# A change to a kernel

A Trainium2 kernel in Tile. Each change is traced through the code before it is run; then its result is given, and at the end why.

## The inputs

From the reference program:

~~~python
D_MODEL = 1024
BATCH = 1
SEQ = 1024
DEPTH = 1
GLA_HEADS = 4
GLA_DK = D_MODEL // 2 // GLA_HEADS
GLA_DV = D_MODEL // GLA_HEADS
GLA_RANK = 16
GLA_GATE_NORM = 16.0
GDN_HEADS = 8
GDN_DK = D_MODEL // GDN_HEADS
GDN_DV = D_MODEL // GDN_HEADS
CONV_K = 4
CHUNK = 64
D_FF = 4 * D_MODEL
EPS = 1e-6
GLA_QK = GLA_HEADS * GLA_DK
GLA_V = GLA_HEADS * GLA_DV
GDN_QK = GDN_HEADS * GDN_DK
GDN_V = GDN_HEADS * GDN_DV
GDN_CONV_DIM = 2 * GDN_QK + GDN_V
IN_WIDTHS = (GLA_QK, GLA_QK, GLA_V, GLA_V, GLA_RANK,
             GDN_CONV_DIM, GDN_V, GDN_HEADS, GDN_HEADS,
             D_MODEL, D_MODEL)
IN_DIM = 2 * GLA_QK + 2 * GLA_V + GLA_RANK + GDN_CONV_DIM + GDN_V + 2 * GDN_HEADS + 2 * D_MODEL
kernel_name = 'hybrid_gla_gdn_gated_merge_block'
_drawn_inputs = setup_inputs
def setup_inputs(seed: int = 0) -> dict:
    key = jax.random.key(seed)
    ks = jax.random.split(key, 24)
    L, D = DEPTH, D_MODEL
    f32 = jnp.float32
    def nrm(k, shape, scale):
        return jax.random.normal(k, shape, f32) * scale
    def gain(k, n):
        return 1.0 + 0.02 * jax.random.normal(k, (L, n), f32)
    dt = jnp.exp(jax.random.uniform(ks[13], (L, GDN_HEADS), f32, np.log(1e-3), np.log(1e-1)))
    return {
        'x': jax.random.normal(ks[0], (BATCH, SEQ, D), f32),
        'c': jax.random.normal(ks[1], (BATCH, D), f32),
        'ada_w': nrm(ks[2], (L, D, 6 * D), D ** -0.5),
        'ada_b': nrm(ks[3], (L, 6 * D), 0.02),
        'pre_mix_w': gain(ks[4], D),
        'post_mix_w': gain(ks[5], D),
        'pre_mlp_w': gain(ks[6], D),
        'post_mlp_w': gain(ks[7], D),
        'w_in': nrm(ks[8], (L, D, IN_DIM), D ** -0.5),
        'gla_w_lr': nrm(ks[9], (L, GLA_RANK, GLA_QK), GLA_RANK ** -0.5),
        'gla_b_lr': nrm(ks[10], (L, GLA_QK), 0.1),
        'gla_onorm_w': gain(ks[11], GLA_DV),
        'gdn_conv_w': nrm(ks[12], (L, CONV_K, GDN_CONV_DIM), CONV_K ** -0.5),
        'gdn_a_log': jnp.log(jax.random.uniform(ks[14], (L, GDN_HEADS), f32, 1.0, 16.0)),
        'gdn_dt_bias': dt + jnp.log(-jnp.expm1(-dt)),
        'gdn_onorm_w': gain(ks[15], GDN_DV),
        'w_branch_gla': nrm(ks[16], (L, GLA_V, D), GLA_V ** -0.5),
        'w_branch_gdn': nrm(ks[17], (L, GDN_V, D), GDN_V ** -0.5),
        'w_out': nrm(ks[18], (L, D, D), D ** -0.5),
        'mlp_w1': nrm(ks[19], (L, D, D_FF), D ** -0.5),
        'mlp_w2': nrm(ks[20], (L, D_FF, D), D_FF ** -0.5),
    }
def setup_inputs(seed=0):
    import zlib
    import numpy as np
    out = dict(_drawn_inputs(seed))
    spreads = {}
    factors = {'pre_mix_w': 3.241,
     'post_mix_w': 4.996,
     'pre_mlp_w': 19.06,
     'post_mlp_w': 24.034,
     'gla_onorm_w': 31.208,
     'gdn_onorm_w': 32.409,
     'gla_b_lr': 3.012}
    for name, (base, spread) in spreads.items():
        noise = np.random.default_rng([zlib.crc32(name.encode()), seed]).standard_normal(out[name].shape)
        drawn = base * np.exp(spread * noise) if base else spread * noise
        out[name] = __import__('jax').numpy.asarray(drawn.astype(out[name].dtype))
    for name, factor in factors.items():
        out[name] = (out[name] * factor).astype(out[name].dtype)
    return out
~~~

## The kernel

This version passes the check below. Parts that the changes do not touch are left out, as marked.

~~~python
from contextlib import ExitStack, nullcontext
import concourse.bass as bass
import concourse.tile as tile
from concourse import mybir
from concourse.masks import make_identity
from concourse._compat import with_exitstack
F32 = mybir.dt.float32
F32R = mybir.dt.float32r
I32 = mybir.dt.int32
U32 = mybir.dt.uint32
AF = mybir.ActivationFunctionType
ALU = mybir.AluOpType
PSUM = bass.MemoryType.PSUM
DRAM = bass.MemoryType.DRAM
D = 1024
S = 1024
NT = 8
EPS = 1e-6
C_AQ, C_AK, C_AV, C_AG, C_LR = 0, 512, 1024, 2048, 3072
C_DQ, C_DK, C_DV, C_DG, C_BETA, C_DA, C_MA, C_MD = 3088, 4112, 5136, 6160, 7184, 7192, 7200, 8224
N4, NWT, NHD, NSL = 30, 8, 4, 2
class InOrder:
    def __init__(self, tc, engine):
        self.tc, self.engine, self.strict, self.last = tc, engine, False, None
    def __getattr__(self, name):
        fn = getattr(self.engine, name)
        if not self.strict:
            return fn
        def call(*args, **kw):
            with self.tc.issue_after(self.last) if self.last else nullcontext():
                r = fn(*args, **kw)
            self.last = r.ins
            return r
        return call
@with_exitstack
def block_kernel(ctx: ExitStack, tc: tile.TileContext, x, c, ada_w, ada_b, pre_mix_w, post_mix_w,
# ... lines 37 to 42 left out
    cp = ctx.enter_context(tc.tile_pool(name="cp", bufs=1))
    sm = ctx.enter_context(tc.tile_pool(name="sm", bufs=3))
    w4 = ctx.enter_context(tc.tile_pool(name="w4", bufs=1))
    rp = ctx.enter_context(tc.tile_pool(name="rp", bufs=2))
    pm = ctx.enter_context(tc.tile_pool(name="pm", bufs=2, space=PSUM))
    pa = ctx.enter_context(tc.tile_pool(name="pa", bufs=4, space=PSUM))
    dr = ctx.enter_context(tc.tile_pool(name="dr", bufs=1, space=DRAM))
    V, A, G, T = engines = [InOrder(tc, e) for e in (nc.vector, nc.scalar, nc.gpsimd, nc.tensor)]
    DMA, ST = nc.sync, nc.scalar
    uid, last = [0], {}
    def nm(p):
        uid[0] += 1
        return f"{p}{uid[0]}"
    tag_bufs = {"w4": N4, "wt": NWT, "hd": NHD, "sl": NSL}
    def t4(shape=(128, 1024), dt=F32, p="t", tag="w4"):
        return w4.tile(list(shape), dt, tag=tag, name=nm(p), bufs=tag_bufs[tag])
    def pmt():
        return pm.tile([128, 1024], F32, tag="pm", name=nm("pm"))
    def pat(shape=(128, 512)):
        return pa.tile(list(shape), F32, tag="pa", name=nm("pa"))
    def dump(name, src, dst=None):
        if dbg and name in dbg:
            DMA.dma_start(dbg[name] if dst is None else dst(dbg[name]), src)
    def rsqrt(v, n):
        if n == 64:
            r, t = t4((128, n), p="rs"), t4((128, n), p="rt")
        else:
            r, t = small(n, "rs"), small(n, "rt")
        V.tensor_scalar(t.bitcast(I32), v.bitcast(I32), 1, None, ALU.logical_shift_right)
        V.tensor_scalar(r.bitcast(I32), t.bitcast(I32), -1.0, float(0x5F3759DF), ALU.mult, ALU.add)
        V.tensor_scalar(v, v, -0.5, None, ALU.mult)
        for _ in range(3):
            if n == 1:
                V.scalar_tensor_tensor(t, r, r, v, ALU.mult, ALU.mult)
            else:
                V.tensor_mul(t, r, r)
                V.tensor_mul(t, t, v)
            last["rs"] = V.scalar_tensor_tensor(r, t, 1.5, r, ALU.add, ALU.mult).ins
        return r
    def small(n, p="s", bufs=3, dt=F32):
        return sm.tile([128, n], dt, tag=f"{p}{n}", name=nm(p), bufs=bufs)
    def silu_half(y):
        t = t4(p="si")
        A.activation(t, y, AF.Tanh)
        V.scalar_tensor_tensor(y, t, 1.0, y, ALU.add, ALU.mult)
        return y
    def silu_twice(ps):
        t = t4(p="si")
        A.activation(t, ps, AF.Tanh, scale=0.5)
        for h_ in (slice(0, 512), slice(512, 1024)):
            last["ev"] = V.scalar_tensor_tensor(t[:, h_], t[:, h_], 1.0, ps[:, h_], ALU.add, ALU.mult).ins
        return t
    def sigmoid(dst, src, eng):
        A.activation(dst, src, AF.Tanh, scale=0.5)
        eng.tensor_scalar(dst, dst, 0.5, 0.5, ALU.mult, ALU.add)
# ... lines 98 to 112 left out
        for dst, src in smalls[2 * i:2 * i + 2]:
            with tc.issue_after(last["ld"]):
                last["ld"] = DMA.dma_start(dst, src).ins
    ident = cp.tile([128, 128], F32, name="ident")
    make_identity(nc, ident)
    onesR = cp.tile([128, 128], F32R, name="onesR")
# ... lines 119 to 122 left out
    raw_lba = rp.tile([128, 8, 32], F32, tag="raw", name=nm("raw"))
    vcol = cp.tile([128, 79], F32, name="vcol")
    ccol = cp.tile([128, 96], F32, name="ccol")
    def ada_acc(acc, off, col0, n=256):
        raw = rp.tile([128, 8, n], F32, tag="raw", name=nm("araw"))
        DMA.dma_start(raw, ada_w[:, col0:col0 + n].rearrange("(k p) c -> p k c", p=128))
        a = acc[:, off:off + n]
        V.tensor_scalar(a, raw[:, 0, :], sc[:, 0:1], None, ALU.mult)
        for k in range(1, 8):
            V.scalar_tensor_tensor(a, raw[:, k, :], sc[:, k:k + 1], a, ALU.mult, ALU.add)
    sh1 = cp.tile([128, 8], F32, name="sh1")
    am1 = cp.tile([128, 8], F32, name="am1")
    sh2 = cp.tile([128, 8], F32, name="sh2")
    am2 = cp.tile([128, 8], F32, name="am2")
    bm1 = cp.tile([128, 8], F32, name="bm1")
    def load_w(w, c0, n=256):
        raw = rp.tile([128, 8, n], F32, tag="raw", name=nm("raw"))
        last["dma"] = DMA.dma_start(raw, w[:, c0:c0 + n].rearrange("(k p) c -> p k c", p=128)).ins
        return raw
    for e in engines:
        e.strict = True
    ssq = cp.tile([128, 8], F32, name="ssq")
    sc = cp.tile([128, 8], F32, name="sc")
    sct = cp.tile([128, 8], F32, name="sct")
    def x_norm(g):
        for i in (2 * g, 2 * g + 1):
            A.activation(t4(p="jk"), xs[i], AF.Square, accum_out=ssq[:, i:i + 1])
        v = small(2, "xv")
        V.tensor_scalar(v, ssq[:, 2 * g:2 * g + 2], 1.0 / D, EPS, ALU.mult, ALU.add)
        r = rsqrt(v, 2)
        for i in range(2):
            (V if i and g == 3 else G).tensor_scalar(xs[2 * g + i], xs[2 * g + i], r[:, i:i + 1], 1.0, ALU.mult, ALU.mult)
    x_norm(0)
    ps = pat()
    T.transpose(ps[:, :79], vt, ident[:79, :79])
    T.transpose(ps[:, 128:224], cvt, ident[:96, :96])
    V.tensor_copy(vcol, ps[:, :79])
    V.tensor_scalar(ccol, ps[:, 128:224], 0.5, None, ALU.mult)
# ... lines 161 to 170 left out
    def ada_load(p):
        for kp in range(4):
            r_ = araw[(p, kp)] = t4((128, 2, 2, 256), p="araw", tag=("hd" if p == 0 else ("sl", "wt")[kp // 2] if p == 1 else "w4"))
            for s_ in range(2):
                with tc.issue_after(last["ld"]):
                    last["ld"] = DMA.dma_start(
                        r_[:, :, s_, :], ada_w[kp * 256:(kp + 1) * 256, s_ * 1024 + p * 256:s_ * 1024 + (p + 1) * 256]
                        .rearrange("(k p) c -> p k c", p=128)).ins
# ... lines 179 to 185 left out
    KPE = (0, 2, 2, 1)
    WARM = 14
    accs, pcol = {}, {}
    def ada_pe(p):
        pcol[p] = [pat()[:, 0:1] for _ in range(4)]
        for k in range(KPE[p]):
            for i, o_ in enumerate(pcol[p]):
                T.matmul(o_, araw[(p, k // 2)][:, k % 2, i // 2, (i % 2) * 128:(i % 2 + 1) * 128], sc[:, k:k + 1],
                         start=(k == 0), stop=False)
# ... lines 195 to 211 left out
    xT = [t4(p="xT") for _ in range(8)]
    banks = [pat() for _ in range(4)]
    for _ in range(2):
        ps = pmt()
        banks += [ps[:, 0:512], ps[:, 512:1024]]
    for i in range(4):
        for d in range(8):
            T.transpose(banks[d][:, i * 128:(i + 1) * 128], xs[i][:, d * 128:(d + 1) * 128], ident)
    for d in range(8):
        A.copy(xT[d][:, :512], banks[d])
    ada_part(0)
    for d0 in (0, 4):
        banks = [pat() for _ in range(4)]
        for i in range(4):
            for d in range(4):
                T.transpose(banks[d][:, i * 128:(i + 1) * 128], xs[4 + i][:, (d0 + d) * 128:(d0 + d + 1) * 128], ident)
        for d in range(4):
            if d0 and d % 2:
                V.tensor_copy(xT[d0 + d][:, 512:], banks[d])
            else:
                A.copy(xT[d0 + d][:, 512:], banks[d])
    ada_load(2)
    ada_load(3)
    hH, hL, hs = [None] * 8, [None] * 8, [None] * 8
    def ada_fin(p):
        if p == 0:
            ps = pat()
            pcol[p] = [ps[:, i:i + 1] for i in range(4)]
        for i, o_ in enumerate(pcol[p]):
            T.matmul(o_, accs[p][:, i // 2, (i % 2) * 128:(i % 2 + 1) * 128], ones[:, 0:1], start=(KPE[p] == 0), stop=True)
        for i, o_ in enumerate(pcol[p]):
            d = slice(2 * p + i % 2, 2 * p + i % 2 + 1)
            if i < 2:
                V.tensor_tensor(sh1[:, d], o_, adab[:, d], ALU.add)
            else:
                V.scalar_tensor_tensor(am1[:, d], o_, premix[:, d], bm1[:, d], ALU.mult, ALU.add)
    def modulate(p):
        def h(E, dst, d):
            if E is A:
                A.activation(dst, xT[d], AF.Identity, scale=am1[:, d:d + 1], bias=sh1[:, d:d + 1])
            else:
                E.tensor_scalar(dst, xT[d], am1[:, d:d + 1], sh1[:, d:d + 1], ALU.mult, ALU.add)
        d0, d1 = 2 * p, 2 * p + 1
        for d in (d0, d1):
            hH[d], hL[d], hs[d] = t4(dt=F32R, p="hH"), t4(dt=F32R, p="hL"), t4(p="h")
            h(A, hH[d], d)
        for d in (d1, d0) if p < 3 else (d0, d1):
# ... lines 259 to 262 left out
    def rhs_full(H, L):
        def get(k, hf, lo):
            t = L[k] if lo else H[k]
            return t[:, hf * 512:(hf + 1) * 512]
        return get
    h_rhs = rhs_full(hH, hL)
    clock = [0]
    agenda = []
    def at(dt, fn):
        agenda.append((clock[0] + dt, len(agenda) + uid[0] * 100000, fn))
        agenda.sort(key=lambda e: e[:2])
        uid[0] += 1
    def run_due():
        while agenda and agenda[0][0] <= clock[0]:
            fn = agenda.pop(0)[2]
            with tc.issue_after(last["pe"]):
                fn()
    def tick():
        clock[0] += 1
        run_due()
    def flush():
        while agenda:
            tick()
    def conv_w_tile(raw_ap, shape, tag="wt", E=G):
        wH = t4(shape, F32R, "wH", tag)
        wL = t4(shape, F32R, "wL", tag)
        A.copy(wH, raw_ap)
        E.tensor_tensor(wL, raw_ap, wH.bitcast(F32), ALU.subtract)
        return wH, wL
    def load_raw(w, c0, n=256):
        return raws0.pop(c0, None) or load_w(w, c0, n)
    def mm3(ps_ap, wh, wl, xh, xl, first, end):
        T.matmul(ps_ap, wh, xh, start=first, stop=False)
        T.matmul(ps_ap, wh, xl, start=False, stop=False)
        last["pe"] = T.matmul(ps_ap, wl, xh, start=False, stop=end).ins
    def dense_k(ps, wH, wL, rhs, k):
        for (wt, lo) in ((wH, 0), (wH, 1), (wL, 0)):
            for hf in range(2):
                last["pe"] = T.matmul(ps[:, hf * 512:(hf + 1) * 512], wt[:, k, :], rhs(k, hf, lo),
                                      start=(k == 0 and wt is wH and lo == 0), stop=(k == 7 and wt is wL)).ins
# ... lines 303 to 309 left out
    def splits():
        for w, c0, n, kt in plan:
            raw = load_raw(w, c0, n)
            if kt == 4:
                yield [conv_w_tile(raw[:, 4 * i:4 * i + 4, :], (128, 4, 256)) for i in range(2)]
            else:
                for i in range(n // 128):
                    yield conv_w_tile(raw[:, :, i * 128:(i + 1) * 128], (128, 8, 128))
        yield None
    ahead = [splits(), None]
    def next_w():
        cur = ahead[1] or next(ahead[0])
        ahead[1] = next(ahead[0])
        return cur
    def dense_b(rhs):
        wH, wL = next_w()
        ps = pmt()
        for k in range(8):
            dense_k(ps, wH, wL, rhs, k)
            tick()
        return ps
    def dense_n(n, rhs):
        for _ in range(n):
            yield dense_b(rhs)
    def first_tiles():
        wS = t4((128, 8, 64), F32R, "wS", "wt")
        A.copy(wS[:, :, 0:32], raw_lba)
        G.tensor_tensor(wS[:, :, 32:64], raw_lba, wS[:, :, 0:32].bitcast(F32), ALU.subtract)
        raw = load_raw(w_in, C_DK)
        wH, wL = [t4((128, 8, 128), F32R, "w0", "wt") for _ in range(2)]
        A.copy(wH, raw)
        pl, pk = pmt(), pmt()
        def mm(k, lo, parts="lk"):
            for part in parts:
                for hf in range(2):
                    hs_ = slice(hf * 512, (hf + 1) * 512)
                    st, sp, r_ = k == 0 and lo == 0, k == 7 and lo == 1, h_rhs(k, hf, lo)
                    if part == "l":
                        T.matmul(pl[:64, hs_], wS[:, k, :], r_, start=st, stop=sp)
                        continue
                    last["pe"] = T.matmul(pk[:, hs_], wH[:, k, :], r_, start=st, stop=False).ins
                    if lo:
                        last["pe"] = T.matmul(pk[:, hs_], wL[:, k, :], h_rhs(k, hf, 0), start=False, stop=sp).ins
        ada_fin(0)
        warm = pat()
        for _ in range(WARM):
            T.transpose(warm[:, :128], ident, ident)
        ada_pe(1)
        ada_part(1)
# ... lines 359 to 384 left out
        sb2 = t4((64, 1024), p="lb2")
        A.copy(sb2, pl[0:64, :])
        V.tensor_copy(sb[0:32], sb2[32:64])
        V.tensor_add(sb[0:32], sb[0:32], sb2[0:32])
# ... lines 389 to 391 left out
    ba_d = dr.tile([2, 8, 1024], F32, name="ba_d")
    gc_d = dr.tile([8, 1024], F32, name="gc_d")
    be_d = dr.tile([8, 1024], F32, name="be_d")
    dec_d = dr.tile([64], F32, name="dec_d")
    betaC = cp.tile([128, 64], F32, name="betaC")
    rbC = cp.tile([128, 64], F32, name="rbC")
    nbrC = cp.tile([128, 64], F32, name="nbrC")
    gcC = cp.tile([128, 64], F32, name="gcC")
    ksC = cp.tile([128, 64], F32, name="ksC")
    beC = cp.tile([128, 64], F32, name="beC")
    decB = cp.tile([128, 64], F32, name="decB")
    def gates_small(sb):
        ST.dma_start(ba_d[0], sb[16:24, :])
        ST.dma_start(ba_d[1], sb[24:32, :])
        with tc.issue_after(last["ev"]):
            V.tensor_copy(lrS[0:32], sb[0:32])
# ... lines 408 to 415 left out
        def sb64(p):
            used[0] += 1
            return tmp64[:, used[0] - 1, :]
        bt, at = sb64("bt"), sb64("at")
        DMA.dma_start(bt, ba_d[0].rearrange("h (t q) -> (h t) q", q=128))
        DMA.dma_start(at, ba_d[1].rearrange("h (t q) -> (h t) q", q=128))
        al = cp.tile([64, 1], F32, name="al")
        dtb = cp.tile([64, 1], F32, name="dtb")
# ... lines 424 to 433 left out
        A.activation(e, e, AF.Exp, scale=-1.0)
# ... lines 435 to 449 left out
        dec = cp.tile([64, 1], F32, name="dec")
        A.activation(dec, gc[:, 127:128], AF.Exp)
        with nc.allow_non_contiguous_dma(reason="tiny"):
            ST.dma_start(dec_d.rearrange("(r u) -> r u", u=1), dec)
        ST.dma_start(gc_d.rearrange("h (t q) -> (h t) q", q=128), gc)
        DMA.dma_start(decB, dec_d.partition_broadcast(128))
        ps = pat()
        for i, src in enumerate((beta, gc, kse)):
            T.transpose(ps[:, i * 64:(i + 1) * 64], src, ident[:64, :64])
        V.tensor_copy(betaC, ps[:, 0:64])
        V.tensor_copy(gcC, ps[:, 64:128])
        V.tensor_copy(ksC, ps[:, 128:192])
        A.activation(beC, gcC, AF.Exp)
        dump("beta", beta)
        dump("gc", gc)
        yield
    kT_d = [dr.tile([128, 1024], F32, name=f"kT_d{h}") for h in range(8)]
    kt_d = [dr.tile([128, 1024], F32, name=f"kt_d{h}") for h in range(8)]
    a21_d = [dr.tile([64, 8, 64], F32, name=f"a21_d{h}") for h in range(8)]
    X_d = dr.tile([128, 64, 64], F32, name="X_d")
    U_d = dr.tile([128, 64, 64], F32, name="U_d")
    def conv(ps, ct):
        y = t4(p="cv")
        A.activation(y, ps, AF.Copy, scale=ccol[:, 3 * 24 + ct:3 * 24 + ct + 1])
        for s in (1, 2, 3):
            last["ev"] = V.scalar_tensor_tensor(y[:, s:], ps[:, :S - s], ccol[:, (3 - s) * 24 + ct:(3 - s) * 24 + ct + 1],
                                                y[:, s:], ALU.mult, ALU.add).ins
        return y
    def r3(t, n=8):
        return t.rearrange("p (t q) -> p t q", t=n)
    def colb(col, n, q=128):
        return col.unsqueeze(2).to_broadcast([col.shape[0], n, q])
    ssK = cp.tile([128, 64], F32, name="ssK")
    quad = cp.tile([128, 4, 32], F32, name="quad")
    for a in range(0, 128, 32):
        V.tensor_copy(quad[a:a + 32], ident[a:a + 32, a:a + 32].unsqueeze(1).to_broadcast([32, 4, 32]))
    QT = 18
    def token_sums(sq, dst, dt, add=0.0):
        z = {}
        def part(hf):
            if not hf:
                z["t"], z["r"] = t4(p="sqt"), small(32, "sqr", 2)
            h_ = slice(hf * 512, (hf + 1) * 512)
            V.transpose(z["t"][:, h_], sq[:, h_])
            V.reduce_sum(z["r"][:, hf * 16:(hf + 1) * 16], r3(z["t"][:, h_], 16), axis=mybir.AxisListType.X)
        def total():
            ps = pat()
            T.matmul(ps[:, 0:32], quad.rearrange("p a b -> p (a b)"), z["r"], start=True, stop=True)
            for c in range(4):
                V.tensor_scalar(dst[32 * c:32 * c + 32], ps[32 * c:32 * c + 32, 0:32].rearrange("p (t c) -> p c t", c=4)[:, c],
                                add, None, ALU.add)
        at(dt, lambda: part(0))
        at(dt + 1, lambda: part(1))
        at(dt + 6, total)
    def gdn_k(h, ps, dt):
        k = silu_half(conv(ps, 8 + h))
        ktok = t4(p="ktok")
        def tr(hf):
            pt = pat()
            for i in range(4):
                T.transpose(pt[:, i * 128:(i + 1) * 128], k[:, (hf * 4 + i) * 128:(hf * 4 + i + 1) * 128], ident)
            for i in range(4):
                j = hf * 4 + i
                A.activation(ktok[:, j * 128:(j + 1) * 128], pt[:, i * 128:(i + 1) * 128], AF.Square,
                             accum_out=ssK[:, h * 8 + j:h * 8 + j + 1])
            A.copy(ktok[:, hf * 512:(hf + 1) * 512], pt)
            if hf:
                ST.dma_start(kt_d[h], ktok)
        at(5, lambda: ST.dma_start(kT_d[h], k))
        at(dt, lambda: tr(0))
        at(dt + 1, lambda: tr(1))
        at(dt + 14, lambda: gdn_A(h, k, 1))
    def decay(gr, h):
        with tc.issue_after(last["ev"]):
            for t in range(NT):
                V.scalar_tensor_tensor(gr[:, t * 128:(t + 1) * 128], gr[:, t * 128:(t + 1) * 128],
                                       gcC[:, h * 8 + t:h * 8 + t + 1], negmask, ALU.subtract, ALU.add)
        A.activation(gr, gr, AF.Exp)
    def gdn_D(h):
        gr = Dk[h] = t4(p="gr", tag="hd")
        DMA.dma_start(gr, gc_d[h].partition_broadcast(128))
        at(4, lambda: decay(gr, h))
    Dk = {}
    def gdn_A(h, kT, dt):
        dt_ = Dk.pop(h)
        a0 = t4(p="a0")
        def gram(hf):
            pt = pat()
            for i in range(4):
                kk = kT[:, (hf * 4 + i) * 128:(hf * 4 + i + 1) * 128]
                T.matmul(pt[:, i * 128:(i + 1) * 128], kk, kk, start=True, stop=True)
            V.tensor_mul(a0[:, hf * 512:(hf + 1) * 512], pt, dt_[:, hf * 512:(hf + 1) * 512])
            if hf:
                at(2, spill)
        def spill():
            a3 = r3(a0)
            xv = X_d[h * 16:(h + 1) * 16].rearrange("(t e) j i -> e j t i", e=2)
            ST.dma_start(xv[0], a3[0:64, :, 0:64])
            ST.dma_start(xv[1], a3[64:128, :, 64:128])
            ST.dma_start(a21_d[h], a3[0:64, :, 64:128])
        at(dt, lambda: gram(0))
        at(dt + 1, lambda: gram(1))
    def key_norms():
        V.tensor_scalar(ssK, ssK, EPS, None, ALU.add)
        r = rsqrt(ssK, 64)
        V.tensor_mul(rbC, r, betaC)
        V.tensor_mul(beC, beC, r)
        V.scalar_tensor_tensor(beC, beC, -1.0, rbC, ALU.mult, ALU.mult)
        V.scalar_tensor_tensor(nbrC, rbC, -1.0, r, ALU.mult, ALU.mult)
        ps = pat()
        T.transpose(ps[0:64, 0:128], nbrC, ident)
        nb = t4((128, 128), p="nbr")
        V.tensor_copy(nb[0:64], ps[0:64, 0:128])
        ST.dma_start(be_d.rearrange("h (t q) -> (h t) q", q=128), nb[0:64])
    def solve():
        RB = 16
        X = [t4((128, RB, 64), p="X") for _ in range(4)]
        nb = small(64, "nb", bufs=1)
        with tc.issue_after(last["dma"]):
            DMA.dma_start(nb, be_d.rearrange("h (u q) -> (h u) q", q=64))
        for b in range(4):
            with tc.issue_after(last["dma"]):
                DMA.dma_start(X[b], X_d[:, b * RB:(b + 1) * RB, :])
        yield
        for b in range(4):
            V.tensor_mul(X[b], X[b], nb.unsqueeze(1).to_broadcast([128, RB, 64]))
            G.affine_select(out=X[b], in_=X[b], compare_op=ALU.is_gt, fill=0.0, base=-b * RB,
                            pattern=[[-1, RB], [1, 64]], channel_multiplier=0)
        yield
        tmp = t4((128, 1024), p="Xt")
        for j in range(1, 63):
            n = 63 - j
            row = X[j // RB][:, j % RB, j + 1:]
            ops, off = [], 0
            for b in sorted(range(4), key=lambda b: (b != (j + 1) // RB, b)):
                m = min((b + 1) * RB, j) - b * RB
                if m <= 0:
                    continue
                tv = tmp[:, off:off + m * n].rearrange("p (a b) -> p a b", a=m)
                off += m * n
                V.tensor_mul(tv, row.unsqueeze(1).to_broadcast([128, m, n]),
                             X[b][:, 0:m, j:j + 1].to_broadcast([128, m, n]))
                ops.append((X[b][:, 0:m, j + 1:], tv))
            for xv, tv in ops:
                V.tensor_add(xv, xv, tv)
            yield
        for b in range(4):
            G.affine_select(out=X[b], in_=X[b], compare_op=ALU.not_equal, fill=1.0, base=-b * RB,
                            pattern=[[-1, RB], [1, 64]], channel_multiplier=0)
            at(3, lambda b=b: ST.dma_start(U_d[:, b * RB:(b + 1) * RB, :], X[b]))
        yield
    Ub = []
    oa_d = [dr.tile([128, 1024], F32, name=f"oa_d{i}") for i in range(8)]
    od_d = [dr.tile([128, 1024], F32, name=f"od_d{i}") for i in range(8)]
    def gdn_head(h):
        U = Ub[h % 2]
# ... lines 606 to 608 left out
        a21 = sm.tile([64, 8, 64], F32, tag="a21", name=nm("a21"), bufs=1)
# ... lines 610 to 615 left out
        def u1():
            t11 = z["t11"] = t4((64, 8, 64), p="t11")
            lo, hi = slice(0, 32), slice(32, 64)
            for a_ in (lo, hi):
                for b_ in (lo, hi):
                    V.transpose(t11[b_, :, a_], U[a_, :, b_])
        def u2():
            py = pat()
            for t in range(NT):
                T.matmul(py[64:128, t * 64:(t + 1) * 64], a21[:, t, :], z["t11"][:, t, :], start=True, stop=True)
            z["yn"] = t4((128, 8, 64), p="yn")
            V.tensor_tensor(z["yn"][64:128], py[64:128, :].rearrange("p (t q) -> p t q", t=8),
                            colb(nbrC[64:128, h * 8:h * 8 + 8], 8, 64), ALU.mult)
        def u3():
            pu = pat()
            for t in range(NT):
                T.matmul(pu[0:64, t * 64:(t + 1) * 64], z["yn"][64:128, t, :], U[64:128, t, 64:128], start=True, stop=True)
            A.copy(U[0:64, :, 64:128], pu[0:64, :].rearrange("p (t q) -> p t q", t=8))
        at(5, u1)
        at(7, u2)
        at(9, u3)
        psq = dense_b(h_rhs)
        q = silu_half(conv(psq, h))
        vq = small(8, "vq")
        qj = t4(p="qj")
        attT = t4(p="attT")
        def att(hf):
            pt = pat()
            for i in range(4):
                sl = slice((hf * 4 + i) * 128, (hf * 4 + i + 1) * 128)
                T.matmul(pt[:, i * 128:(i + 1) * 128], kT[:, sl], q[:, sl], start=True, stop=True)
            V.tensor_mul(attT[:, hf * 512:(hf + 1) * 512], pt, Dt[:, hf * 512:(hf + 1) * 512])
        at(6, lambda: att(0))
        at(7, lambda: att(1))
        at(8, lambda: A.activation(qj, q, AF.Square))
        token_sums(qj, vq, QT, EPS)
        psv = dense_b(h_rhs)
        ktok, eg = t4(p="kt", tag="hd"), t4(p="eg")
        DMA.dma_start(ktok, kt_d[h])
        DMA.dma_start(eg, gc_d[h].partition_broadcast(128))
        A.activation(eg, eg, AF.Exp)
        vv = silu_half(conv(psv, 16 + h))
        bv = t4(p="bv")
        G.tensor_tensor(eg, q, eg, ALU.mult)
        qd = eg
        G.tensor_tensor(r3(ktok), r3(ktok), colb(ksC[:, h * 8:h * 8 + 8], 8), ALU.mult)
        ks = ktok
        def vt_(hf):
            pt = pat()
            for i in range(4):
                t = hf * 4 + i
                T.transpose(pt[:, i * 128:(i + 1) * 128], vv[:, t * 128:(t + 1) * 128], ident)
            V.tensor_tensor(r3(bv)[:, hf * 4:hf * 4 + 4, :], r3(pt, 4),
                            colb(rbC[:, h * 8 + hf * 4:h * 8 + hf * 4 + 4], 4), ALU.mult)
        at(6, lambda: vt_(0))
        at(7, lambda: vt_(1))
        if h == 7:
            for i in range(4):
                at(i + 1, oa_s.more)
        psg = dense_b(h_rhs)
        sg = silu_twice(psg)
        ob = t4(p="ob")
        so = small(8, "so")
        rqs = small(8, "rqs")
        c = {"st": None}
        def c0(t):
            sl = slice(t * 128, (t + 1) * 128)
            pk = pat()
            T.matmul(pk[:, :128], kT[:, sl], c["st"], start=True, stop=True)
            V.scalar_tensor_tensor(bv[:, sl], pk[:, :128], beC[:, h * 8 + t:h * 8 + t + 1], bv[:, sl], ALU.mult, ALU.add)
        def c1(t):
            pv = pat()
            T.matmul(pv[:, :128], U[:, t, :], bv[:, t * 128:(t + 1) * 128], start=True, stop=True)
            vn = c["vn"] = sm.tile([128, 128], F32, tag="vn", name=nm("vn"), bufs=3)
            V.tensor_copy(vn, pv[:, :128])
        def c2(t):
            sl = slice(t * 128, (t + 1) * 128)
            i, hf, st, vn = t % 4, t // 4, c["st"], c["vn"]
            if t < NT - 1:
                pS = pat()
                T.matmul(pS[:, :128], ks[:, sl], vn, start=True, stop=True)
                sn = c["st"] = sm.tile([128, 128], F32, tag="st", name=nm("st"), bufs=3)
                if t:
                    V.scalar_tensor_tensor(sn, st, decB[:, h * 8 + t:h * 8 + t + 1], pS[:, :128], ALU.mult, ALU.add)
                else:
                    V.tensor_copy(sn, pS[:, :128])
            if i == 0:
                c["po"] = pat()
            po = c["po"]
            T.matmul(po[:, i * 128:(i + 1) * 128], attT[:, sl], vn, start=True, stop=(t == 0))
            if t:
                T.matmul(po[:, i * 128:(i + 1) * 128], qd[:, sl], st, start=False, stop=True)
            if i == 3:
                for i in range(4):
                    t_ = hf * 4 + i
                    A.activation(ob[:, t_ * 128:(t_ + 1) * 128], po[:, i * 128:(i + 1) * 128], AF.Square,
                                 accum_out=so[:, t_:t_ + 1])
                A.copy(ob[:, hf * 512:(hf + 1) * 512], po)
            if t == NT - 1:
                rq = rsqrt(vq, 8)
                V.tensor_scalar(rqs, rq, 128.0 ** -0.5, None, ALU.mult)
                rr = small(8, "rr")
                V.tensor_mul(rr, rqs, rqs)
                V.tensor_mul(rr, rr, so)
                V.tensor_scalar(rr, rr, 1.0 / 128, EPS, ALU.mult, ALU.add)
                ro = rsqrt(rr, 8)
                rf = small(8, "rf")
                V.tensor_mul(rf, ro, rqs)
                G.tensor_tensor(r3(ob), r3(ob), colb(rf, 8), ALU.mult)
        def fin(hf):
            pt = pat()
            for i in range(4):
                t = hf * 4 + i
                T.transpose(pt[:, i * 128:(i + 1) * 128], ob[:, t * 128:(t + 1) * 128], ident)
            V.scalar_tensor_tensor(sg[:, hf * 512:(hf + 1) * 512], pt, don, sg[:, hf * 512:(hf + 1) * 512], ALU.mult, ALU.mult)
            if hf:
                at(2, lambda: ST.dma_start(od_d[h], sg))
                dump("odT", sg, lambda t: t[h * 128:(h + 1) * 128, :])
        for t in range(NT):
# ... lines 735 to 743 left out
    def gla_gate(hh):
        b, m = t4(p="b"), t4(p="zm")
        def lr(hf):
            pz, hs_ = pat(), slice(hf * 512, (hf + 1) * 512)
            T.matmul(pz, wlrS[:, hh * 128:(hh + 1) * 128], lrS[:, hs_], start=True, stop=True)
            A.activation(b[:, hs_], pz, AF.Abs, bias=blr[:, hh:hh + 1])
            V.tensor_scalar(m[:, hs_], pz, blr[:, hh:hh + 1], 0.0, ALU.add, ALU.min)
        def decays():
            A.activation(b, b, AF.Exp, scale=-1.0)
            A.activation(b, b, AF.Ln, bias=1.0)
            G.tensor_tensor(m, m, b, ALU.subtract)
            V.tensor_tensor_scan(b, smask[0], m, 0.0, ALU.mult, ALU.add)
            A.activation(m, b, AF.Exp, scale=1.0 / 16)
            A.activation(b, b, AF.Exp, scale=-1.0 / 16)
            dec = small(16, "gdec")
            V.tensor_copy(dec, m.rearrange("p (t q) -> p t q", q=64)[:, :, 63])
            gates[hh] = m, b, dec
# ... lines 761 to 763 left out
    def gla_head(hh):
# ... lines 765 to 774 left out
        at_, d2 = gatt[0], dec.rearrange("p (t e) -> p t e", e=2)
        d12 = small(8, "d12")
        V.tensor_mul(d12, d2[:, :, 0], d2[:, :, 1])
        qH, qL = t4(dt=F32R, p="qd"), t4(dt=F32R, p="qd")
        kst, kstL = t4(dt=F32R, p="kst"), t4(dt=F32R, p="kst")
        atH, atL = t4((128, 8, 128), F32R, p="at"), t4((128, 8, 128), F32R, p="at")
        def scores(hf):
            pt = pat()
            for i in range(4):
                t = hf * 4 + i
                c0, c1 = slice(t * 128, t * 128 + 64), slice(t * 128 + 64, t * 128 + 128)
                T.matmul(pt[0:64, i * 128:i * 128 + 64], ki[:, c0], qd[:, c0], start=True, stop=True)
                T.matmul(pt[0:64, i * 128 + 64:i * 128 + 128], ks[:, c0], qd[:, c1], start=True, stop=True)
                T.matmul(pt[64:128, i * 128 + 64:i * 128 + 128], ki[:, c1], qd[:, c1], start=True, stop=True)
            p3 = r3(pt, 4)
            V.copy_predicated(at_[0:64, hf * 4:hf * 4 + 4, :], cmask[0:64, :].unsqueeze(1).to_broadcast([64, 4, 128]), p3[0:64])
            V.copy_predicated(at_[64:128, hf * 4:hf * 4 + 4, 64:128],
                              cmask[64:128, 64:128].unsqueeze(1).to_broadcast([64, 4, 64]), p3[64:128, :, 64:128])
            a_ = slice(hf * 4, hf * 4 + 4)
            A.copy(atH[:, a_], at_[:, a_])
            V.tensor_tensor(atL[:, a_], at_[:, a_], atH[:, a_].bitcast(F32), ALU.subtract)
            if hf:
# ... lines 797 to 799 left out
                G.tensor_tensor(qd4[:, :, 1, :], qd4[:, :, 1, :], colb(d2[:, :, 0], 8, 64), ALU.mult)
                A.copy(qH, qd)
                V.tensor_tensor(qL, qd, qH.bitcast(F32), ALU.subtract)
        def ktr(hf):
            pt = pat()
            for i in range(4):
                t = hf * 4 + i
                T.transpose(pt[:, i * 128:(i + 1) * 128], ks[:, t * 128:(t + 1) * 128], ident)
            k_ = slice(hf * 512, (hf + 1) * 512)
            A.copy(kst[:, k_], pt)
            V.tensor_tensor(kstL[:, k_], pt, kst[:, k_].bitcast(F32), ALU.subtract)
        at(6, lambda: scores(0))
# ... lines 812 to 816 left out
        for g in range(2):
            ps = pmt()
            vtile, vlow = t4((128, 4, 256), F32R, p="v"), t4((128, 4, 256), F32R, p="v", tag="hd")
            for i in range(4):
                tok = slice((g * 4 + i) * 128, (g * 4 + i + 1) * 128)
                pp = ps[:, i * 256:(i + 1) * 256]
                for k in range(8):
# ... lines 824 to 827 left out
                    if k % 4 == 3:
                        tick()
            A.copy(vtile, r3(ps, 4))
            V.tensor_tensor(vlow, r3(ps, 4), vtile.bitcast(F32), ALU.subtract)
            vts.append((vtile, vlow))
        ob = [t4((128, 4, 256), p="go") for _ in range(2)]
        so = small(8, "gso")
        sts = t4((128, 2, 2, 256), F32R, p="sts")
        c = {"st": None}
        def state(t):
            st, sl = c["st"], slice(t * 128, (t + 1) * 128)
            vh, vl = [v_[:, t % 4, :] for v_ in vts[t // 4]]
            pS = pat()
            mm3(pS[:, :256], kst[:, sl], kstL[:, sl], vh, vl, True, True)
            sn = c["st"] = sm.tile([128, 256], F32, tag="gst", name=nm("gst"), bufs=3)
            if t:
                V.scalar_tensor_tensor(sn, st, d12[:, t:t + 1], pS[:, :256], ALU.mult, ALU.add)
            else:
                V.tensor_copy(sn, pS[:, :256])
            A.copy(sts[:, t % 2, 0], sn)
            V.tensor_tensor(sts[:, t % 2, 1], sn, sts[:, t % 2, 0].bitcast(F32), ALU.subtract)
        def step(t):
            sl = slice(t * 128, (t + 1) * 128)
            vh, vl = [v_[:, t % 4, :] for v_ in vts[t // 4]]
            e = t % 2
            if e == 0:
                c["po"] = pat()
            po = c["po"]
            mm3(po[:, e * 256:(e + 1) * 256], atH[:, t, :], atL[:, t, :], vh, vl, True, t == 0)
            if t:
                sp = sts[:, (t - 1) % 2]
                mm3(po[:, e * 256:(e + 1) * 256], qH[:, sl], qL[:, sl], sp[:, 0], sp[:, 1], False, True)
            if t < NT - 2:
                state(t + 1)
            if e:
                for t_ in (t - 1, t):
                    A.activation(ob[t // 4][:, t_ % 4, :], po[:, (t_ % 2) * 256:(t_ % 2 + 1) * 256], AF.Square,
                                 accum_out=so[:, t_:t_ + 1])
                A.copy(ob[t // 4][:, t % 4 - 1:t % 4 + 1, :], po.rearrange("p (t q) -> p t q", t=2))
            if t == NT - 1:
                V.tensor_scalar(so, so, 1.0 / 256, EPS, ALU.mult, ALU.add)
                r = rsqrt(so, 8)
                for g in range(2):
# ... lines 871 to 879 left out
        def fin(ft, g):
            pt = pat()
            for i in range(4):
                T.transpose(pt[:, i * 128:(i + 1) * 128], ob[g][:, i, ft * 128:(ft + 1) * 128], ident)
            s_ = sg[ft][:, g * 512:(g + 1) * 512]
            V.scalar_tensor_tensor(s_, pt, gon[:, ft:ft + 1], s_, ALU.mult, ALU.mult)
            if g:
                at(2, lambda: ST.dma_start(oa_d[hh * 2 + ft], sg[ft]))
                dump("oaT", sg[ft], lambda t: t[(hh * 2 + ft) * 128:(hh * 2 + ft + 1) * 128, :])
        for i in range(4):
            at(4 + i, lambda i=i: fin(i // 2, i % 2))
    sig_d = [[dr.tile([128, 1024], F32, name=f"sg_d{i}_{j}") for j in range(8)] for i in range(2)]
    def branch_gate(i):
        for j, ps in enumerate(dense_n(8, h_rhs)):
            s_ = t4(p="sig")
            sigmoid(s_, ps, G)
            at(4, lambda s_=s_, j=j: ST.dma_start(sig_d[i][j], s_))
            yield
    sb_lba, pk0 = first_tiles()
    cmask = cp.tile([128, 128], U32, name="cmask")
    negmask = cp.tile([128, 128], F32, name="negmask")
    with tc.issue_after(G.last):
        causal = t4((128, 128), p="causal")
        G.memset(causal, 1.0)
        G.affine_select(out=causal, in_=causal, compare_op=ALU.is_ge, fill=0.0, base=0,
                        pattern=[[1, 128]], channel_multiplier=-1)
        G.tensor_copy(cmask, causal)
        G.memset(negmask, 0.0)
        G.affine_select(out=negmask, in_=negmask, compare_op=ALU.is_ge, fill=-1e30, base=0,
                        pattern=[[1, 128]], channel_multiplier=-1)
    gs = gates_small(sb_lba)
    def key_tiles():
        with tc.issue_after(G.last), tc.issue_after(A.last):
            ahead[1] = next(ahead[0])
        yield pk0
        yield from dense_n(7, h_rhs)
    for h, ps in enumerate(key_tiles()):
        gdn_k(h, ps, 7)
        if h == 0:
            next(gs)
        elif h == 1:
            next(gs)
        if h:
            gdn_D(h - 1)
    gdn_D(7)
    sv = solve()
    at(10, key_norms)
    at(26, lambda: next(sv))
    for j in range(64):
        at(34 + j * 30 // 16, lambda: next(sv, None))
    smask[0] = t4(p="smask")
    G.memset(smask[0], 1.0)
    G.memset(smask[0].rearrange("p (t q) -> p t q", q=64)[:, :, 0:1], 0.0)
    for i in range(2):
        for j, _ in enumerate(branch_gate(i)):
            if (i, j) == (1, 6):
                gla_gate(0)
    def col_sums(acc, use):
        H, L = [t4(dt=F32R, p="aS", tag="hd") for _ in range(2)]
        A.copy(H, acc)
        G.tensor_tensor(L, acc, H.bitcast(F32), ALU.subtract)
        def half(hf):
            ps, hs_ = pat(), slice(hf * 512, (hf + 1) * 512)
            T.matmul(ps, onesR, H[:, hs_], start=True, stop=False)
            T.matmul(ps, onesR, L[:, hs_], start=False, stop=True)
            use(ps, hf)
        at(5, lambda: half(0))
        at(6, lambda: half(1))
    def gate_row(acc, j0, wvec, dst):
        gw = t4(p="gw", tag="sl")
        br = t4(p="br", tag="sl")
        DMA.dma_start(gw, ada_b[0][j0 * 128:j0 * 128 + 1024].partition_broadcast(128))
        DMA.dma_start(br, wvec[0].partition_broadcast(128))
        def use(ps, hf):
            V.tensor_tensor(gw[:, hf * 512:(hf + 1) * 512], ps, gw[:, hf * 512:(hf + 1) * 512], ALU.add)
            if hf:
                V.tensor_tensor(gw, gw, br, ALU.mult)
                at(2, lambda: ST.dma_start(dst, gw))
        col_sums(acc, use)
    def ada_cols(acc, dst, j0, then=None):
        tm = t4((128, 4, 128), p="tm", tag="sl")
        def use(ps, hf):
            V.tensor_tensor(tm, r3(ps, 4), ident.unsqueeze(1).to_broadcast([128, 4, 128]), ALU.mult)
            V.reduce_sum(dst[:, 4 * hf:4 * hf + 4], tm, axis=mybir.AxisListType.X)
            if hf:
                V.tensor_tensor(dst, dst, adab[:, j0:j0 + 8], ALU.add)
                if then:
                    then()
        col_sums(acc, use)
    gw_d = [dr.tile([128, 1024], F32, name=f"gw_d{i}") for i in range(2)]
# ... lines 970 to 986 left out
    gatt.append(t4((128, 8, 128), p="gatt"))
# ... lines 988 to 992 left out
    class Split:
        def __init__(self, srcs):
            self.srcs, self.H, self.L = srcs, [], []
        def more(self):
            k = len(self.H)
            f = t4(p="os", tag="hd")
            DMA.dma_start(f, self.srcs[k])
            self.H.append(t4(dt=F32R, p="oH"))
            self.L.append(t4(dt=F32R, p="oL"))
            V.tensor_copy(self.H[k], f)
            (G if k % 2 else V).tensor_tensor(self.L[k], f, self.H[k].bitcast(F32), ALU.subtract)
        def rest(self):
            while len(self.H) < 8:
                self.more()
            return rhs_full(self.H, self.L)
# ... lines 1008 to 1014 left out
    def load_sig(i, j):
        s_ = t4(p="sl", tag="sl")
        DMA.dma_start(s_, sig_d[i][j])
        return s_
    za = []
    for j, ps in enumerate(dense_n(8, oa_s.rest())):
# ... lines 1021 to 1029 left out
    for j, ps in enumerate(dense_n(8, od_s.rest())):
# ... lines 1031 to 1034 left out
        for kp, hf in {1: ((0, 0), (0, 1)), 3: ((1, 0), (1, 1)), 5: ((2, 0),), 7: ((3, 0), (2, 1), (3, 1))}.get(j, ()):
            H = mH[kp][hf] = t4((128, 2, 512), F32R, "mH")
            L = mL[kp][hf] = t4((128, 2, 512), F32R, "mL")
# ... lines 1038 to 1042 left out
    for k2 in range(4):
        raw = rp.tile([128, 2, 1024], F32, tag="raw", name=nm("raw"))
# ... lines 1045 to 1049 left out
    x1_d = [dr.tile([128, 1024], F32, name=f"x1_d{i}") for i in range(8)]
# ... lines 1051 to 1053 left out
    for t in range(NT):
        hf, to = t // 4, (t % 4) * 128
        ps = pmt()
        for k in range(8):
            H, L = mH[k // 2][hf][:, k % 2, to:to + 128], mL[k // 2][hf][:, k % 2, to:to + 128]
# ... lines 1059 to 1065 left out
        jk = t4(p="jk")
        v = small(1, "cv")
        A.activation(jk, ps, AF.Square, accum_out=v)
        V.tensor_scalar(v, v, 1.0 / D, EPS, ALU.mult, ALU.add)
        r = rsqrt(v, 1)
        V.scalar_tensor_tensor(jk, ps, r, gw1, ALU.mult, ALU.mult)
        V.tensor_add(xr, xr, jk)
        at(5, lambda xr=xr, t=t: ST.dma_start(x1_d[t], xr))
        dump("x1", xr, lambda z: z[t * 128:(t + 1) * 128, :])
        v = small(1, "cv")
        A.activation(jk, xr, AF.Square, accum_out=v)
        V.tensor_scalar(v, v, 1.0 / D, EPS, ALU.mult, ALU.add)
        r = rsqrt(v, 1)
        V.tensor_scalar(jk, xr, r, None, ALU.mult)
        h2 = t4((128, 8, 128), p="h2")
        h2s.append(h2)
        def tr(g, jk=jk, h2=h2):
            pt = pat()
            for i in range(4):
                T.transpose(pt[:, i * 128:(i + 1) * 128], jk[:, (g * 4 + i) * 128:(g * 4 + i + 1) * 128], ident)
            for i in range(4):
                k = g * 4 + i
                A.activation(h2[:, k, :], pt[:, i * 128:(i + 1) * 128], AF.Identity, scale=am2[:, k:k + 1], bias=sh2[:, k:k + 1])
        def split(hf=hf):
            for kp in range(4):
                H = gH[kp][hf] = t4((128, 2, 512), F32R, "gH")
                L = gL[kp][hf] = t4((128, 2, 512), F32R, "gL")
                for i in range(4):
                    src = h2s[hf * 4 + i][:, 2 * kp:2 * kp + 2, :]
                    h_, l_ = H[:, :, i * 128:(i + 1) * 128], L[:, :, i * 128:(i + 1) * 128]
                    V.tensor_copy(h_, src)
                    V.tensor_tensor(l_, src, h_.bitcast(F32), ALU.subtract)
        at(9, lambda tr=tr: tr(0))
        at(10, lambda tr=tr: tr(1))
        if t % 4 == 3:
            at(11, split)
    NG = 16
    w1t, yt = {}, {}
    def load_w1(g):
        raw = load_raw(mlp_w1, g * 256)
        w1t[g] = [conv_w_tile(raw[:, :, i * 128:(i + 1) * 128], (128, 8, 128)) for i in range(2)]
    def mlp1(g, hf):
        ps = pmt()
# ... lines 1109 to 1116 left out
        A.activation(r, ps, AF.Relu)
        A.activation(r, r, AF.Square)
        H, L = t4((128, 2, 512), F32R, "yH"), t4((128, 2, 512), F32R, "yL")
        r_ = r.rearrange("p (t q) -> p t q", t=2)
# ... lines 1121 to 1123 left out
    def load_w2(g):
        raw = rp.tile([128, 2, 1024], F32, tag="raw", name=nm("raw"))
        DMA.dma_start(raw, mlp_w2[g * 256:(g + 1) * 256, :].rearrange("(k p) c -> p k c", p=128))
        return [conv_w_tile(raw[:, i, :], (128, 1024)) for i in range(2)]
    yacc, post = [None] * NT, []
    gw2 = [None]
    def mlp2(g, w2, toks):
        for t in toks:
            hf, to = t // 4, (t % 4) * 128
            halves = t == NT - 1 and g[-1] == NG - 1
            ps = [pat(), pat()] if halves else pmt()
            for cfs in ((0,), (1,)) if halves else ((0, 1),):
                for g_ in g:
                    H, L = yt[(g_, hf)]
# ... lines 1138 to 1152 left out
    def finish(t, ps):
        ya, xr, jk, yg, end = yacc[t], t4(p="xr"), t4(p="jk"), t4(p="yg"), t == NT - 1
        DMA.dma_start(xr, x1_d[t])
        parts = [slice(0, 512), slice(512, 1024)] if end else [slice(0, 1024)]
        v2 = small(2, "fv")
        for i, c_ in enumerate(parts):
            add = V.tensor_tensor(ya[:, c_], ps[i] if end else ps, ya[:, c_], ALU.add).ins
            sq = A.activation(jk[:, c_], ya[:, c_], AF.Square, accum_out=v2[:, i:i + 1]).ins
        for i, c_ in enumerate(parts):
            ins = (V if end and not i else G).tensor_tensor(yg[:, c_], ya[:, c_], gw2[0][:, c_], ALU.mult).ins
        while post:
            post.pop()(add, sq, ins)
        v = small(1, "cv")
        if end:
            V.tensor_add(v, v2[:, 0:1], v2[:, 1:2])
        V.tensor_scalar(v, v if end else v2[:, 0:1], 1.0 / D, EPS, ALU.mult, ALU.add)
        r = rsqrt(v, 1)
        def scale(add, sq, ins):
            if t == NT - 2:
                with tc.issue_after(add):
                    V.scalar_tensor_tensor(xr, yg, r, xr, ALU.mult, ALU.add)
            else:
                with tc.issue_after(sq):
                    A.activation(yg, yg, AF.Copy, scale=r)
                with tc.issue_after(ins):
                    G.tensor_tensor(xr, xr, yg, ALU.add)
            DMA.dma_start(out[t * 128:(t + 1) * 128, :], xr)
        if not end:
            post.append(scale)
        else:
            for i, c_ in enumerate(parts):
                V.scalar_tensor_tensor(xr[:, c_], yg[:, c_], r, xr[:, c_], ALU.mult, ALU.add)
                (ST if i else DMA).dma_start(out[t * 128:(t + 1) * 128, c_], xr[:, c_])
    load_w1(0)
    load_w1(1)
# ... lines 1188 to 1209 left out
_INS = ['x', 'c', 'ada_w', 'ada_b', 'pre_mix_w', 'post_mix_w', 'pre_mlp_w', 'post_mlp_w', 'w_in', 'gla_w_lr',
        'gla_b_lr', 'gla_onorm_w', 'gdn_conv_w', 'gdn_a_log', 'gdn_dt_bias', 'gdn_onorm_w', 'w_branch_gla',
        'w_branch_gdn', 'w_out', 'mlp_w1', 'mlp_w2']
_OUTS = [((1, 1024, 1024), 'float32')]
def kernel(**inputs):
    import numpy as _np
    import concourse.bacc as _bacc
    import concourse.tile as _tile
    from concourse import mybir as _mybir
    from concourse.bass_utils import run_bass_kernel_spmd as _run
    nc = _bacc.Bacc("TRN2", target_bir_lowering=False, num_devices=1)
    arrays, args = {}, []
    for name in _INS:
        a = _np.ascontiguousarray(inputs[name])
        arrays[f"in_{name}_dram"] = a
        args.append(nc.dram_tensor(f"in_{name}_dram", a.shape, _mybir.dt.from_np(a.dtype), kind="ExternalInput").ap())
    for i, (shape, dtype) in enumerate(_OUTS):
        dt = _mybir.dt.from_np(_np.dtype(dtype))
        args.append(nc.dram_tensor(f"out_{i}_dram", shape, dt, kind="ExternalOutput").ap())
    with _tile.TileContext(nc) as tc:
# ... lines 1230 to 1233 left out
~~~

## The check

Each version is built for the chip and then run in the instruction-level simulator with its race detector on. The run must end, and the outputs must be finite and agree with the reference within bounds. A version can fail by a data race, a semaphore race, a deadlock, NaN or inf, wrong values, a read of memory that it has not written, or a refusal by the build. The simulator fills memory that was never written with NaN and refuses most reads of bytes that still belong to an earlier tile. Tile gives a tile its slot at its first write; tiles of one tag take their slots in the order in which the code first writes them, while other ready work may be reordered; a deadlock over slots is found when the kernel is built.

## Change 1, to the kernel above

~~~diff
--- before.py
+++ after.py
@@ -484,6 +484,12 @@
     for a in range(0, 128, 32):
         V.tensor_copy(quad[a:a + 32], ident[a:a + 32, a:a + 32].unsqueeze(1).to_broadcast([32, 4, 32]))
     QT = 18
+    def quad_sums(z, dst, add):
+        ps = pat()
+        T.matmul(ps[:, 0:32], quad.rearrange("p a b -> p (a b)"), z, start=True, stop=True)
+        for c in range(4):
+            V.tensor_scalar(dst[32 * c:32 * c + 32], ps[32 * c:32 * c + 32, 0:32].rearrange("p (t c) -> p c t", c=4)[:, c],
+                            add, None, ALU.add)
     def token_sums(sq, dst, dt, add=0.0):
         z = {}
         def part(hf):
@@ -492,32 +498,27 @@
             h_ = slice(hf * 512, (hf + 1) * 512)
             V.transpose(z["t"][:, h_], sq[:, h_])
             V.reduce_sum(z["r"][:, hf * 16:(hf + 1) * 16], r3(z["t"][:, h_], 16), axis=mybir.AxisListType.X)
-        def total():
-            ps = pat()
-            T.matmul(ps[:, 0:32], quad.rearrange("p a b -> p (a b)"), z["r"], start=True, stop=True)
-            for c in range(4):
-                V.tensor_scalar(dst[32 * c:32 * c + 32], ps[32 * c:32 * c + 32, 0:32].rearrange("p (t c) -> p c t", c=4)[:, c],
-                                add, None, ALU.add)
         at(dt, lambda: part(0))
         at(dt + 1, lambda: part(1))
-        at(dt + 6, total)
+        at(dt + 6, lambda: quad_sums(z["r"], dst, add))
     def gdn_k(h, ps, dt):
         k = silu_half(conv(ps, 8 + h))
-        ktok = t4(p="ktok")
+        kb = t4(p="kb")
         def tr(hf):
-            pt = pat()
-            for i in range(4):
-                T.transpose(pt[:, i * 128:(i + 1) * 128], k[:, (hf * 4 + i) * 128:(hf * 4 + i + 1) * 128], ident)
-            for i in range(4):
-                j = hf * 4 + i
-                A.activation(ktok[:, j * 128:(j + 1) * 128], pt[:, i * 128:(i + 1) * 128], AF.Square,
-                             accum_out=ssK[:, h * 8 + j:h * 8 + j + 1])
-            A.copy(ktok[:, hf * 512:(hf + 1) * 512], pt)
+            V.transpose(kb[:, hf * 512:(hf + 1) * 512], k[:, hf * 512:(hf + 1) * 512])
             if hf:
-                ST.dma_start(kt_d[h], ktok)
+                for a in range(4):
+                    ST.dma_start(kt_d[h].rearrange("(c p) (t a f) -> a p t c f", c=4, t=8, a=4)[a],
+                                 kb[32 * a:32 * a + 32].rearrange("p (t c f) -> p t c f", t=8, c=4))
+                A.activation(kb, kb, AF.Square)
+        def sums():
+            z = small(32, "sqr", 2)
+            V.reduce_sum(z, r3(kb, 32), axis=mybir.AxisListType.X)
+            at(2, lambda: quad_sums(z, ssK[:, h * 8:h * 8 + 8], EPS))
         at(5, lambda: ST.dma_start(kT_d[h], k))
         at(dt, lambda: tr(0))
         at(dt + 1, lambda: tr(1))
+        at(dt + 5, sums)
         at(dt + 14, lambda: gdn_A(h, k, 1))
     def decay(gr, h):
         with tc.issue_after(last["ev"]):
@@ -550,7 +551,6 @@
         at(dt, lambda: gram(0))
         at(dt + 1, lambda: gram(1))
     def key_norms():
-        V.tensor_scalar(ssK, ssK, EPS, None, ALU.add)
         r = rsqrt(ssK, 64)
         V.tensor_mul(rbC, r, betaC)
         V.tensor_mul(beC, beC, r)
@@ -687,7 +687,10 @@
             pv = pat()
             T.matmul(pv[:, :128], U[:, t, :], bv[:, t * 128:(t + 1) * 128], start=True, stop=True)
             vn = c["vn"] = sm.tile([128, 128], F32, tag="vn", name=nm("vn"), bufs=3)
-            V.tensor_copy(vn, pv[:, :128])
+            if t:
+                V.tensor_copy(vn, pv[:, :128])
+            else:
+                A.copy(vn, pv[:, :128])
         def c2(t):
             sl = slice(t * 128, (t + 1) * 128)
             i, hf, st, vn = t % 4, t // 4, c["st"], c["vn"]
@@ -698,7 +701,7 @@
                 if t:
                     V.scalar_tensor_tensor(sn, st, decB[:, h * 8 + t:h * 8 + t + 1], pS[:, :128], ALU.mult, ALU.add)
                 else:
-                    V.tensor_copy(sn, pS[:, :128])
+                    A.copy(sn, pS[:, :128])
             if i == 0:
                 c["po"] = pat()
             po = c["po"]
@@ -923,7 +926,7 @@
             gdn_D(h - 1)
     gdn_D(7)
     sv = solve()
-    at(10, key_norms)
+    at(16, key_norms)
     at(26, lambda: next(sv))
     for j in range(64):
         at(34 + j * 30 // 16, lambda: next(sv, None))
~~~

### Trace

1. The hunks in order.
 - Hunk 1 adds `quad_sums(z, dst, add)`: one `pa` PSUM tile, `quad`, four partition-quadrant writes to `dst`.
 - Hunk 2 makes `token_sums` call it. In `gdn_k`, `ktok` becomes `kb` (tag `w4`), PE transposes become `V.transpose`, one store to `kt_d[h]` becomes four, a Square runs in place, and `sums` uses a `sqr32` tile (2 bufs) and writes `ssK`.
 - Hunk 3 removes the EPS add in `key_norms`.
 - Hunks 4 and 5 move the t = 0 copies into `vn` and `sn` to `A`.
 - Hunk 6 moves `key_norms` from +10 to +16.

2. `quad_sums` and `token_sums`. The body equals the removed `total`. `quad[32a+p, b, q]` is `ident[p, q]` within each block, so the matmul gives out[(b,q), j] = sum over a of z[32a+q, j]. The view `"p (t c) -> p c t"` at c picks j = 4t+c, so `dst[32c+q, t]` receives token 128t+32c+q. The lambda evaluates `z["r"]` at dt+6, after `part(0)` at dt has set it. Input and output of each `tensor_scalar` start at partition 32c. The `token_sums` use is the same computation as before.

3. What does `V.transpose(kb[:, ...], k[:, ...])` hold? It transposes 32×32 blocks, as the Trainium skill's VectorE page says: the result is a grid of independently transposed blocks, not a full transpose. So kb[32a+p, 128t+32c+f] = k[32a+f, 128t+32c+p]. Both operands are fp32 SBUF over 128 partitions. The two halves (0:512, 512:1024) cover all 1024 columns before any whole-tile read, because the stores and the Square sit under `if hf:`.

4. Does `kt_d[h]` keep its old layout? Old: `kt_d[p', 128t+F] = k[F, 128t+p']`.
 - The new destination `"(c p) (t a f) -> a p t c f"` at a is row 32c+p, column 128t+32a+f. Its source element is kb[32a+p, 128t+32c+f] = k[32a+f, 128t+32c+p].
 - With F = 32a+f and p' = 32c+p this is the old content. First: a=0,t=0,c=0 puts kb[0:32, 0:32] at rows 0:32, columns 0:32. Middle: a=2,t=3,c=1 puts kb[64:96, 416:448] at rows 32:64, columns 448:480. Last: a=3,t=7,c=3 puts kb[96:128, 992:1024] at rows 96:128, columns 992:1024.
 - Four transfers of 32×1024 elements cover 128×1024 exactly once. The reader `DMA.dma_start(ktok, kt_d[h])` overlaps all four and so depends on each.

5. Is that transfer legal?
 - The SBUF side takes partitions from dim 0 (32 rows from 32a); later dims stay within a 1024-element row, as SBUF access rules demand. The DRAM side has steps 1024, 128, 32768, 1 with counts 32, 8, 4, 32: four dims as written.
 - The last dim is contiguous, 32 fp32 = 128 bytes. There are 32·8·4 = 1024 runs per transfer, and dim 0 of 32 spreads over 16 engines, 64 runs each: far below the 65,535 descriptor limit stated on the DMA page of the Trainium skill.
 - Might the builder refuse four dims? No printed transfer before this one plainly has four on the DRAM side, and `ada_load` issues its two `s_` parts separately. No printed line states a smaller limit, and the skill mentions a 4-D shape variant for DMA copies. This remains a builder risk, not a finding.

6. Can the Square overwrite `kb` while stores still read it? `A.activation(kb, kb, AF.Square)` follows the four `ST.dma_start` in program order. It writes bytes those transfers read, so Tile gives it waits on their completion. The transfers are issued from the same ACT queue and must precede the Square there because it depends on them. ACT stalls for the transfers; it waits on nothing later, so no cycle forms.

7. `sums`: at dt+5 = 12, `r3(kb, 32)` views [128, 32, 32] and the reduction gives z[32a+p, j] = sum over f of k² for token 32j+p. That is the input form of step 2. It reads ACT's output through a tracked dependency. At tick 14 `quad_sums` writes `ssK[:, h*8:h*8+8]`, 8 columns, which equals the 8 values of t. The old accumulation put token j*128+p at `ssK[p, h*8+j]`: same layout. `z` is local to each call, so the lambda holds the right tile.

8. Is EPS applied once? `quad_sums(z, ..., EPS)` adds it for each head, and the add in `key_norms` is gone. All 64 columns are written, h = 0..7. `rsqrt(ssK, 64)` then gets sum + EPS as before.

9. Ordering with `key_norms`. Let C be the clock after the last key tile. For h = 7: `tr` at C+7 and C+8, `sums` at C+12, `quad_sums` at C+14, `key_norms` at C+16. At the old +10 it would have preceded the last sums; the move covers that. Is +16 too late for its readers? `be_d` is loaded by the first `next(sv)` at C+26, and the last `spill` runs at C+21+2+2 = C+25. `rbC`, `beC` and `nbrC` are read in printed `gdn_head` lines, whose head phase follows the branch gates. So producers stay ahead in program order.

10. Slots.
 - `sqr32`: each z lives from tick 12 to 14 of its head, heads are 8 ticks apart, and there are two slots. `token_sums` asks for the same tag with the same bufs, later.
 - `w4`: `ktok` was first written at dt, as `kb` is; `kb` is held four ticks longer. With `hH` and `hL` at 16 of 30, about 3 to 4 live k tiles (until the gram near tick 23), one or two `kb`, one or two `a0`, and short-lived `si`, the count stays under 30. First-phase tiles in unseen lines are not counted, but `first_tiles` code is unchanged.
 - `pa`: `tr` used two tiles per head; one shorter use in `quad_sums` replaces them. Each is read on DVE before reuse.

11. `vn` and `sn` at t = 0. ACT may read PSUM and write fp32 SBUF. `vn` gets `pv[:, :128]` after its matmul, and the following matmuls in `c2` read it by a tracked dependency. `sn` is read as `st` at t = 1 by PE and DVE, also tracked. Different PSUM tiles never share a bank while live, and the same-bank PE and ACT accesses are serialised. Slot releases depend on earlier instructions, so the three-slot `vn` and `st` rings form no cycle. Parts of `gdn_head` are left out, but not these accesses.

12. Removed code: the PE transposes and the ACT squares with `accum_out` on `ssK` carried only waits for `ktok`, `pt` and `ssK`. Their remaining consumers (`kt_d` readers, `rsqrt`) now depend on the new writers. Summation order changes only fp32 rounding.

13. Weighing: layout, EPS, clock order and slots all close. The riskiest new access is the four-dim store to `kt_d[h]`; its content closes by `kb[32 * a:32 * a + 32].rearrange("p (t c f) -> p t c f", t=8, c=4)` against the destination view, and only a builder limit on dims could still refuse it. The in-place Square is ordered behind it. The forecast is a pass, with build refusal as the main residual risk.

Verdict before the run: it passes the check (chance of passing: 77 in 100).

### Result

The version passed the check.

## Why change 1 passed

A near version read memory that it had not written, or went out of bounds:

~~~text
RuntimeError: Attempt to read data for sbuf tensor ssK_431 (id: 88) accessed memory that's partially uninitialized
~~~

From that version to this one:

~~~diff
--- before.py
+++ after.py
@@ -927,5 +927,5 @@
     gdn_D(7)
     sv = solve()
-    at(10, key_norms)
+    at(16, key_norms)
     at(26, lambda: next(sv))
     for j in range(64):
~~~

The delicate point is when `ssK` becomes complete. The change moves the write of head 7's eight columns later.

Let C be the clock when `gdn_k(7, ps, 7)` is called. No tick follows before `key_norms` is queued.
- The old `tr` wrote `ssK` at C+7 and C+8.
- The new `at(dt + 5, sums)` runs at C+12. Its `at(2, lambda: quad_sums(z, ssK[:, h * 8:h * 8 + 8], EPS))` writes at C+14.

`at(16, key_norms)` comes after that. It also precedes `at(26, lambda: next(sv))`, whose first step loads `be_d`, which `key_norms` stores.

The near version differs only by `at(10, key_norms)`. There `rsqrt(ssK, 64)` is emitted at C+10, before anything has written `ssK[:, 56:64]`. Head 6, called eight ticks earlier, finishes at C+6, so only those eight columns are missing. That fits the message "sbuf tensor ssK_431 ... partially uninitialized".

The rule comes from the code plus the message. Tile draws dependencies from accesses already traced, so it cannot make a read wait for a write emitted later. The simulator then reports the unwritten bytes.

The replacement layout also agrees with the old one: token 128t+32c+q lands at `ssK[32c+q, h*8+t]`, with `EPS` added once.

On a chip. No chip run of this version is shown, and a pass in the simulator leaves that open.

The trace in hindsight. The forecast was right. Step 9 decided it: sums at C+12, columns written at C+14, `key_norms` at C+16, and the old +10 too early. The near run confirms that comparison. Step 12 is false where removed code "carried only waits for `ktok`, `pt` and `ssK`": the PE transposes also read `k` and so waited for its DVE write; the later Gram matmuls read `k` with their own dependency. The pass settles step 5's doubt about the build accepting this store, and step 10's partial slot estimate, which left out tiles in unseen lines. Step 13 ranked that store as the riskiest access, while the near run shows the tick of `key_norms` mattered at least as much.

To carry over. When a change moves a buffer's last write to a later agenda tick, add up the nested `at` delays for the final iteration and check that the whole-buffer reader is queued after it and still ahead of its own consumers.
